# A change to a kernel

A Trainium2 kernel in raw Bass. Each change is traced through the code before it is run; then its result is given, and at the end why.

## The inputs

From the reference program:

~~~python
D_MODEL = 2048
BATCH = 1
SEQ = 256
DEPTH = 1
N_MIXERS = 2
N_HEADS = 16
HEAD_DIM = 128
N_KV_GROUPS = 4
HEADS_PER_GROUP = N_HEADS // N_KV_GROUPS
CMP_BLOCK = 32
CMP_STRIDE = 16
CMP_HIDDEN = 2 * HEAD_DIM
SEL_BLOCK = 64
SEL_TOPK = 16
WINDOW = 512
Q_BLOCK = 128
N_GATES = 3
KV_WIDTH = N_KV_GROUPS * HEAD_DIM
NSA_IN_COLS = N_HEADS * HEAD_DIM + 6 * KV_WIDTH + N_GATES * N_HEADS
REL_BUCKETS = 32
REL_MAX_DIST = 128
SSM_GROUP = 16
SSM_GROUPS = D_MODEL // SSM_GROUP
SSM_STATE = 64
D_FF = ((8 * D_MODEL + 2) // 3 + 255) // 256 * 256
N_NSA_LAYERS = (DEPTH + N_MIXERS - 1) // N_MIXERS
N_S5_LAYERS = DEPTH // N_MIXERS
RMS_EPS = 1e-6
NEG_INF = -1e30
FORCE_SCORE = 1e9
MIX_WIDTH = D_MODEL
BLOCK = 128
EPS = 1e-6
SWA_HEADS = 16
SWA_KV_HEADS = 2
SWA_HEAD_DIM = 64
SWA_GROUP = SWA_HEADS // SWA_KV_HEADS
WINDOW_2 = 128
MLA_HEADS = 8
MLA_Q_RANK = 384
MLA_KV_RANK = 128
MLA_NOPE_DIM = 128
MLA_ROPE_DIM = 64
MLA_V_DIM = 128
MLA_QK_DIM = MLA_NOPE_DIM + MLA_ROPE_DIM
def setup_inputs(seed=0):
    out = dict(first_inputs(seed))
    for name, value in second_inputs(seed + 1).items():
        if name != "x":
            out[name + "_2"] = value
    return out
def setup_inputs(seed=0):
    import zlib
    import numpy as np
    out = dict(_drawn_inputs(seed))
    spreads = {}
    factors = {'mix_norm_g': 7.388,
     'ffn_norm_g': 4.024,
     'final_norm_g': 2.806,
     'cmp_pos_k': 8.0,
     'b_mod_2': 3.729,
     'attn_norm_g_2': 8.0,
     'swa_sinks_2': 45.867,
     'rel_bias_2': 3.033,
     'mla_q_norm_g_2': 8.0,
     'mla_kv_norm_g_2': 8.0,
     'mlp_norm_g_2': 6.159,
     'final_norm_g_2': 7.775}
    for name, (base, spread) in spreads.items():
        noise = np.random.default_rng([zlib.crc32(name.encode()), seed]).standard_normal(out[name].shape)
        drawn = base * np.exp(spread * noise) if base else spread * noise
        out[name] = __import__('jax').numpy.asarray(drawn.astype(out[name].dtype))
    for name, factor in factors.items():
        out[name] = (out[name] * factor).astype(out[name].dtype)
    return out
~~~

## The kernel

This version passes the check below. Parts that the changes do not touch are left out, as marked.

~~~python
import math
from collections import deque
import numpy as np
import concourse.bass as bass
from concourse import mybir
F32 = mybir.dt.float32
F32R = mybir.dt.float32r
ALU = mybir.AluOpType
ACT = mybir.ActivationFunctionType
AX_X = mybir.AxisListType.X
S = 256
D = 2048
KT = D // 128
FF1 = 5632
FF2 = 8192
NEG = -1e30
EPS = 1e-6
NRAW = 4
KB = 1024
BASE = 16 * KB + 128
IN_NAMES = [
    "x", "rel_bias", "mix_norm_g", "ffn_norm_g", "final_norm_g", "nsa_w_in", "nsa_w_out",
# ... lines 23 to 32 left out
    def onehot(dist, far):
        t = np.zeros((33, len(dist)), np.float32)
        for i, d in enumerate(dist):
            if 0 <= d < far:
                t[bucket[d], i] = 1.0
            else:
                t[32, i] = 1.0
        return t
# ... lines 41 to 54 left out
WIDE = [("w", 0, 0, 0, 2 * S), ("w", 128, 1, 0, 2 * S)]
TOK512 = [("t0", 0, 0, 0, 512), ("t1", 0, 1, 0, 512)]
CMP = [("c", 0, 0, 0, 256)]
class Plan:
    def __init__(self):
        self.slabs, self.chunks, self.parts, self.order = [], [], [], []
        self.loads = []
        self.bank_turn = {}
        self.bank_count = {b: 0 for b in range(4, 8)}
    def slab(self, kind, arg, w, row0, kts, c0, ncol, groups, x, per=None, base=0, cols=None):
        per = per or max(1, min(8, 2048 // ncol))
        s = dict(tail={("down1z", 12): 1, ("out2", 12): 1, ("down2z", 12): 2}.get((kind, arg), 0), i=len(self.slabs), kind=kind, arg=arg, w=w, row0=row0, kts=kts, c0=c0, nc=ncol,
                 groups=groups, x=x, base=base, cols=cols or slice(c0, c0 + ncol), reg=len(self.slabs) % 2)
        s["list"] = [(s, k, min(per, kts - k), k + per >= kts) for k in range(0, kts, per)]
        self.slabs.append(s)
        return s
    def queue(self, *together):
        for i in range(max(len(s["list"]) for s in together)):
            for s in together:
                if i < len(s["list"]):
                    n = len(self.chunks)
                    _, _, nk, last = s["list"][i]
                    self.chunks.append(s["list"][i])
                    h = nk if nk == 4 and s["groups"] is WIDE else (nk + 1) // 2
                    for a, z in ((0, h), (h, nk)):
                        if z > a:
                            self.parts.append((n, a, z))
                    s["end"] = len(self.parts)
    def chain(self, chunks):
        for c in chunks:
            n = len(self.chunks)
            self.chunks.append(c)
            h = c[2] // 2
            whole = c[2] == 4 and (c[1] > 4 or c[1] == 4 and c[0]["arg"] == 1)
            self.parts += [(n, 0, 4)] if whole else [(n, 0, h), (n, h, c[2])]
    def mix(self, some, others):
        pairs = zip([c for s in some for c in s["list"]], [c for s in others for c in s["list"]])
        self.chain([c for pair in pairs for c in pair])
    def uses(self, unit, *banks):
        for b in banks:
            self.bank_turn[unit, b] = self.bank_count[b]
            self.bank_count[b] += 1
    def put(self, *unit):
        self.order.append(unit)
XTILES = [(0, 2), (2, 4), (4, 8), (8, 12), (12, 16)]
XSPLIT = {(0, 2): 2, (1, 2): 3, (0, 4): 4}
XLOAD = {0: [0], 1: [1], 3: [2], 5: [3], 6: [4]}
STEP_FIRST = (86, 110, 418)
BANKS_OF = {"toep": (5, 7), "gates": (5,), "kcc": (4,), "vcc": (5,), "cscore": (6,), "cturn": (6,), "cmpturn": (4,),
            "scores": (4, 5), "turn": (6,), "values": (7,), "vrows": (5,), "xturn": (4, 5), "rowcast": (6,)}
def make_plan():
    P = Plan()
    slab, queue, put = P.slab, P.queue, P.put
    w = "nsa_w_in"
    nsa = {kind: [slab(kind, i, w, 0, KT, c + 256 * i, 256, WIDE, "h1") for i in range(2)]
           for kind, c in (("kc", 2048), ("vc", 2560), ("ks", 3072), ("kw", 4096))}
    nsa["vs"] = slab("vs", 0, w, 0, KT, 3584, 512, TOK512, "h1")
# ... lines 112 to 130 left out
    nsa_end = len(P.parts)
    def down(kind, w, row0, kts, x, pair=False):
        new = [slab(kind, 4 * i, w, row0, kts, 512 * i, 512, TOK512, x) for i in range(4)]
        if pair:
            queue(new[0], new[1])
        else:
            queue(new[0])
            queue(new[1])
        queue(new[2])
        queue(new[3])
        return new
    out1 = down("out1", "nsa_w_out", 0, KT, "h2", True)
    out1_end = len(P.parts)
    ffn1, P.down1_end = [], []
# ... lines 145 to 153 left out
        P.down1z_up = len(P.parts)
# ... lines 155 to 159 left out
    W = "w_in_2"
# ... lines 161 to 165 left out
                  cols=[*range(1664, 1856), *range(1824, 1856), *range(1792, 1824)])
    queue(sl_qa[0], sl_qa[1])
    for s in (sl_ka, sl_qa[2], sl_qa[3], sl_cq, sl_ckv):
        queue(s)
    in2_end = len(P.parts)
    def uq_columns(j):
        nope = [192 * h + c for h in (2 * j, 2 * j + 1) for c in range(128)]
        rope = [192 * h + 128 + c for h in (2 * j, 2 * j + 1) for c in range(64)]
        return nope + rope
    uq = [slab("uq", j, "w_uq_2", 0, 3, 0, 384,
               [("f", 0, 0, 0, S), ("f", 128, 0, 256, S), ("f", 256, 1, 0, S)], "cq", per=3,
               cols=uq_columns(j))
          for j in range(4)]
    ukv = [slab("ukv", j, "w_ukv_2", 0, 1, 512 * j, 512,
                [("f", 0, 0, 0, S), ("f", 256, 0, 256, S), ("v0", 0, 1, 0, 256), ("v1", 0, 1, 256, 256)], "ckv", per=1)
           for j in range(4)]
    for s in uq + ukv:
        queue(s)
    out2 = down("out2", "w_out_2", 0, KT, "h5", True)
    out2_end = len(P.parts)
    ffn2, P.down2_end = [], []
    for pi, (s0, n) in enumerate(((0, 12), (12, 10), (22, 10))):
        up = [slab("relu", j, "w_ff1_2", 0, KT, 256 * (s0 + j), 256, WIDE, "u6" if s0 + j < 2 else "h6",
                   per=4 if s0 + j < 2 else None)
              for j in range(n)]
        for j, s in enumerate(up):
            s["hid"] = 22 + s0 + j
# ... lines 193 to 200 left out
    P.chunk_at, P.laid, P.chunk_no = {}, {}, {}
    for n, (s, k, nk, _) in enumerate(P.chunks):
        P.chunk_no[s["i"], k] = n
        P.chunk_at[n] = P.laid.get(s["w"], 0)
        P.laid[s["w"]] = P.chunk_at[n] + 128 * nk * s["nc"]
    P.nsa_end, P.out1_end, P.ffn1_end, P.in2_end, P.out2_end = nsa_end, out1_end, ffn1_end, in2_end, out2_end
# ... lines 207 to 225 left out
    have = {"h1": 0, "h2": 0, "h3": 0, "h5": 0, "u4": 0, "u6": 0, "row": 0, "rstd": False}
    unscaled = []
    normed = {"h4": 0, "h6": 0}
    hooks, products = {}, []
    flushing = []
    gemvs = deque(("g", (p, j)) for p in range(6) for j in range(16))
    for r in range(2):
        gemvs.extend([("row", r), None] + [("s", 4 * r + i) for i in range(4)])
    def unit(*u):
        P.uses(u, *BANKS_OF.get(u[0], ()))
        if u[0] == "latent":
            P.uses(("sum", 3), 6)
        put(*u)
        if u[0] == "xturn" and u[1] == "h3":
            have["h3"] = u[2] + 4
        if u[0] == "rowcast":
            have["row"] = u[1]
            put("rowkeep", u[1])
        if u == ("rowcast", 0):
            have["rstd"] = True
            while unscaled:
                put("feat", unscaled.pop(0))
    def load(what, i):
        P.loads.append((what, i))
        put("load", len(P.loads) - 1)
        return len(P.loads) - 1
# ... lines 252 to 265 left out
    def step():
        u, done = side.popleft(), len(P.order)
        if u is None:
            return False
        if callable(u):
            u()
        else:
            unit(*u)
        return len(P.order) > done
    def flush_later():
        todo = later[:]
        later.clear()
        for u in todo:
            unit(*u)
    def tick():
        st["due"] += st["rate"]
        while st["due"] >= 1:
            st["due"] -= 1
            if side and step() and st["owing"]:
                st["owing"] = 2
        if st["owing"] == 2:
            st["owing"] = 0
            split()
    def drain():
        while side:
            step()
# ... lines 292 to 297 left out
        what, i = g
# ... lines 299 to 309 left out
    def make_u(x, m):
        assert have[x] == m
        put("usplit", x, m)
        have[x] = m + 2
    def make_norm(x):
        put("prod", x, normed[x])
        products.append((x, normed[x]))
        normed[x] += 1
    def parts_of_products(name):
        for p in products:
            put(name, *p)
        if name == "low":
            products.clear()
    def hook(s, kx, f, *a):
        hooks.setdefault((s["i"], kx), []).append((f, a))
    def x_ready(s, k):
# ... lines 326 to 339 left out
    def row_half(s, h):
        put("half", s["i"], h)
        if s["kind"] == "down1z":
            put("gainhalf", s["arg"], h)
        else:
            put("sqhalf", 2 if s["kind"] == "out2" else 3, s["arg"], h)
# ... lines 346 to 401 left out
    def make_first(x):
        put("prod", x, 0)
        make_u("u" + x[1], 12)
        make_u("u" + x[1], 14)
        products.append((x, 0))
        normed[x] = 1
    def keep():
        st["kept"] += 1
# ... lines 410 to 447 left out
    P.part_of = part_of
    step_first = set(STEP_FIRST)
    def split_or_step():
        if st["split"] in step_first:
            step_first.discard(st["split"])
            st["owing"] = 1
        else:
            split()
    def run_chunk():
# ... lines 457 to 512 left out
        while st["credit"] >= 1:
            st["credit"] -= 1
            next_gemv()
    def run(*ss):
        for _ in range(sum(len(s["list"]) for s in ss)):
            run_chunk()
# ... lines 519 to 546 left out
    P.split_no, P.put_no = {}, {}
    hl_end = {"h2": nsa_end, "h5": in2_end}
    def hl_free(x, k):
        return hl_end[x] - (3 - k // 4 if x == "h2" else 0)
    P.hl_free = hl_free
    def flush(x):
        while got[x] and st["parts"] >= hl_free(x, got[x][0]):
            ks = [got[x].pop(0)]
            while got[x] and len(ks) < 4 and got[x][0] // 4 == ks[0] // 4:
                ks.append(got[x].pop(0))
            for k in ks:
                P.split_no[x, k] = st["splits"] + 1
            st["splits"] += 1
            if x == "h2":
                P.h2_splits = st["splits"]
            put("hsplit", x, ks[0], len(ks))
            have[x] = ks[-1] + 1
    st["splits"] = st["puts"] = 0
    flushing.append("h2")
    def tiles(x, k):
        return [k] if x == "h2" or k < 8 else [2 * k - 8, 2 * k - 7]
    def attention(at, lo, n, last, x):
        for i in range(lo, n + 3 if last else n):
            if i >= 1:
                def s0(i=i):
                    if i - 1 < n and at + i > 1:
                        put("soft3", at + i - 1)
                    if i >= 2 and i - 2 < n:
                        unit("turn", at + i - 2, 0)
                side.append(s0)
            def s1(i=i):
                if i < n:
                    unit("scores", at + i)
                    put("soft1", at + i)
            side.append(s1)
            def s2(i=i):
                if 0 <= i - 2 < n:
                    unit("turn", at + i - 2, 1)
                if i < n:
                    put("soft2", at + i)
                    if at + i == 0:
                        put("soft3", 0)
            side.append(s2)
            if i >= 3:
                def s3(i=i):
                    unit("values", at + i - 3)
                    put("out", at + i - 3)
                    k = i - 3
                    if at + k == 27:
                        put("warm", 1)
                    own = tiles(x, k)
                    if st["parts"] >= hl_free(x, own[0]) and (x == "h2" or k >= 8):
                        flush(x)
                        st["puts"] += 1
                        P.put_no[at + k] = st["puts"]
                        have[x] = own[-1] + 1
                    else:
                        got[x] += own
                side.append(s3)
# ... lines 606 to 637 left out
    put("qrzero")
    run(sl_ka)
    st["rate"] = 0.8
    attention(16, 0, 8, False, "h5")
    run(*sl_qa[2:4])
    run(sl_cq)
    run(sl_ckv)
    flush("h5")
    later.append(("latent",))
    hook(uq[2], 1, put, "swap", 0)
    hook(uq[3], 1, put, "rope", 0)
    hook(ukv[0], 0, put, "swap", 1)
    hook(out2[0], 1, put, "rope", 1)
    run(*uq)
    drain()
    run(*ukv)
    st["rate"] = 1.5
    attention(16, 8, 12, True, "h5")
    run(out2[0], out2[1])
    run(out2[2], out2[3])
    for up, dn in ffn2:
        run(*up)
        run(*dn)
    assert st["cursor"] == len(P.chunks) and not side and not later and not hooks
    return P
class Waits:
    def __init__(self, e):
        self.e, self.seen = e, {}
    def wait_ge(self, sem, v):
        if v > self.seen.get(sem.num, 0):
            self.seen[sem.num] = v
            self.e.wait_ge(sem, v)
def build(nc, A, out):
    P = make_plan()
    ORDER, SLABS, CHUNKS, PARTS = P.order, P.slabs, P.chunks, P.parts
# ... lines 673 to 679 left out
    def sem(name):
        return nc.alloc_semaphore(name)
    def sb(name, shape, dt=F32, offset=None):
        size = int(np.prod(shape[1:])) * 4
        if offset is None:
            offset = at[0]
            at[0] += (size + 31) // 32 * 32
        return nc.alloc_sbuf_tensor_at("m_" + name, shape, dt, offset=offset)
# ... lines 688 to 707 left out
    SK = sb("SK", [128, 8, 4])
# ... lines 709 to 725 left out
    X = sb("X", [128, 2, D], offset=big_at)
    HL = sb("HL", [128, KT, 2, S], F32R)
    HI, LO = HL[:, :, 0, :], HL[:, :, 1, :]
    RAW = [sb(f"RAW{i}", [128, 2048]) for i in range(NRAW)]
    WHI = [sb(f"WHI{i}", [128, 1024], F32R) for i in range(4)]
    WLO = [sb(f"WLO{i}", [128, 1024], F32R) for i in range(4)]
    acc_at = at[0]
    CROW = sb("CROW", [128, D])
    U = at[0]
    assert U + 76 * KB <= 229344, (U, 229344 - U)
    def un(name, shape, kb, dt=F32):
        return sb(name, shape, dt, offset=U + int(kb * KB))
    OH = un("OH", [33, 768], 16)
    R16a = un("R16a", [16, 384], 24)
    qT = un("qT", [128, 16, S], 0)
# ... lines 741 to 745 left out
    Vpad = un("Vpad", [128, 16, 128], 48)
    glT = un("glT", [128, S], 56)
    PcT = un("PcT", [128, 4, S], 56)
# ... lines 749 to 752 left out
    Z = un("Z", [128, 32, 60], 68)
    ZR = [un(f"ZR{i}", [128, 256], 60 + 4 * i) for i in range(2)]
    ZHL = [un(f"ZHL{i}", [128, 32, 2, 60], 32 * i, F32R) for i in range(2)]
# ... lines 756 to 758 left out
    HIDH = un("HIDH", [128, 24, S], 0, F32R)
    HIDL = un("HIDL", [128, 24, S], 24, F32R)
    H3 = un("H3", [128, KT, 2, S], 0, F32R)
    H3H, H3L = H3[:, :, 0, :], H3[:, :, 1, :]
    HXH = un("HXH", [128, 8, S], 32, F32R)
    HXL = un("HXL", [128, 8, S], 40, F32R)
    SA = [un(f"SA{i}", [128, 4, S], 48 + 4 * i) for i in range(2)]
    HT = [un(f"HT{i}", [128, 4, S], 56 + 4 * i) for i in range(2)]
    JUNKX = un("JUNKX", [128, D], 48)
    GROW = un("GROW", [128, D], 64)
    JUNK = un("JUNK", [128, 512], 72)
    GATED = un("GATED", [128, 2, 512], 72)
    XG = un("XG", [128, 2, D], 0)
    XGT = un("XGT", [128, KT, S], 16)
# ... lines 773 to 775 left out
    CQH = un("CQH", [128, 4, S], 16, F32R)
    CQL = un("CQL", [128, 4, S], 20, F32R)
# ... lines 778 to 787 left out
    CSQ = sb("CSQ", [128, 4, S], offset=big_at + 8 * KB)
    qnT = sb("qnT", [128, 8, S], offset=big_at)
    qrT = un("qrT", [128, 4, S], 56)
    KR = un("KR", [128, S], 60)
    knT = un("knT", [128, 8, S], 32)
    vb = un("vb", [128, 2, 1024], 40)
    YROW = un("YROW", [128, 2, D], 48)
# ... lines 795 to 797 left out
    region = [nc.alloc_psum_tensor(f"region{i}", [128, 2, 512], F32) for i in range(2)]
    bank = {i: nc.alloc_psum_tensor(f"bank{i}", [128, 512], F32) for i in range(4, 8)}
    ss = bank[6][:, 0:S]
    shift_rows = [nc.dram_tensor(n, [D], F32, kind="Internal").ap() for n in ("shift_in2", "shift_up2")]
    gate_rows = [nc.dram_tensor(n, [D], F32, kind="Internal").ap() for n in ("gate_out2", "gate_down2")]
    toep = [nc.dram_tensor(n, [16, 384], F32, kind="Internal").ap() for n in ("toepA", "toepB")]
    cols, bmod, posT = consts[:, 0:100], consts[:, 100:196], consts[:, 196:260]
# ... lines 805 to 823 left out
    b_out = {b: sem(f"b_out{b}") for b in range(4, 8)}
# ... lines 825 to 827 left out
    a_std, a_norm, a_sumsq, a_lat, a_vb, a_put, a_store = [sem(n) for n in (
        "a_std", "a_norm", "a_sumsq", "a_lat", "a_vb", "a_put", "a_store")]
    v_set, v_h1, v_feat, v_scaled, v_lo, v_x, v_mod, v_rstd, v_vzero, v_pc0, v_cmp, v_cp = [sem(n) for n in (
        "v_set", "v_h1", "v_feat", "v_scaled", "v_lo", "v_x", "v_mod", "v_rstd", "v_vzero", "v_pc0", "v_cmp", "v_cp")]
    v_nm, v_sk, v_step, v_p, v_hsplit, v_h3, v_hid, v_hidlo, v_ht, v_norm, v_gained, v_stat, v_spread = [sem(n) for n in (
        "v_nm", "v_sk", "v_step", "v_p", "v_hsplit", "v_h3", "v_hid", "v_hidlo", "v_ht", "v_norm", "v_gained", "v_stat", "v_spread")]
    v_gates, v_sinks, v_latlo, v_rope, v_gmul, v_yg, v_store = [sem(n) for n in (
        "v_gates", "v_sinks", "v_latlo", "v_rope", "v_gmul", "v_yg", "v_store")]
    a_zhi, a_cright, a_gelu, v_zlo = [sem(n) for n in ("a_zhi", "a_cright", "a_gelu", "v_zlo")]
    v_z = sem("v_z")
    a_rowsq = sem("a_rowsq")
    v_warm, p_warm = sem("v_warm"), sem("p_warm")
    a_gl, a_gates, v_gsum, v_hidv = [sem(n) for n in ("a_gl", "a_gates", "v_gsum", "v_hidv")]
    free_sem = {0: r_out[0], 1: r_out[1], "x": v_x}
    def halves(s):
        return [region[s["reg"]][:, b, :] for b in range(2)]
    def left(s):
        return region[s["reg"]][:, :, 0:S]
    def right(s):
        return region[s["reg"]][:, :, S:2 * S]
    def stacked(u, n):
        return WHI[u % 4][:, 0:96 * n].rearrange("p (k a n) -> p k a n", k=n, a=2)
    def by_token(t, n):
        a = t[:, :]
        return bass.AP(tensor=a.tensor, offset=a.offset, ap=[list(a.ap[0]), [0, n], [1, S]])
    def spread(a, n):
        return bass.AP(tensor=a.tensor, offset=a.offset, ap=[list(d) for d in a.ap] + [[0, n]])
    def from_right(a, first, n, jump=1):
        return bass.AP(tensor=a.tensor, offset=a.offset + first, ap=[list(d) for d in a.ap[:-1]] + [[-jump, n]])
    def block_sums(half):
        return bank[4][:, 256:496].rearrange("p (m h c) -> p m h c", m=2, h=2)[:, :, half, :]
    def two(b):
        return b[:, :].rearrange("p (m s) -> p m s", m=2)
    def name_slab(kind, arg=0):
        return next(s for s in SLABS if s["kind"] == kind and s["arg"] == arg)
    def freed(kind, arg=0):
        s = name_slab(kind, arg)
        return free_sem[s["free"][0]], s["free"][1]
    def ready(kind, arg=0):
        s = name_slab(kind, arg)
        return v_feat, s["feat"]
    def turn_no(unit, b):
        return P.bank_turn[unit, b]
    def filled(unit, b):
        return P.bank_turn[unit, b] + 1
    def head_tile(i):
        return ("h2", i) if i < 16 else ("h5", i - 16 if i < 24 else 2 * (i - 24) + 8)
    def unit_of(x, k):
        return k if x == "h2" else 16 + k if k < 8 else 24 + (k - 8) // 2
    def turned(i, br):
        return 2 * i + br + 1
    def tensor_program(e):
        w = Waits(e)
        w.wait_ge(v_set, 1)
        for _ in range(7):
# ... lines 883 to 886 left out
        e.matmul(bank[7][:, :], WLO[3][:, 0:128], WLO[3][:, 0:512], start=True, stop=True).then_inc(p_warm, 1)
        def bank_empty(unit, b):
            w.wait_ge(b_out[b], turn_no(unit, b))
        def tile_of(s, kx):
# ... lines 891 to 893 left out
            elif x == "h1":
                w.wait_ge(a_h1, kx + 1)
                w.wait_ge(v_h1, kx + 1)
                xh, xl = HI[:, kx, :], LO[:, kx, :]
            elif x in ("h2", "h5"):
                if (x, kx) in P.split_no:
                    w.wait_ge(a_hsplit, P.split_no[x, kx])
                    w.wait_ge(v_hsplit, P.split_no[x, kx])
                else:
                    w.wait_ge(b_out[7], filled(("values", unit_of(x, kx)), 7))
                xh, xl = HI[:, kx, :], LO[:, kx, :]
            elif x == "h3":
                w.wait_ge(b_out[4 + kx % 4 // 2], filled(("xturn", "h3", kx // 4 * 4), 4 + kx % 4 // 2))
                xh, xl = H3H[:, kx, :], H3L[:, kx, :]
            elif x in ("u4", "u6"):
                w.wait_ge(a_u, kx // 2 + (1 if x == "u4" else 9))
                w.wait_ge(v_u, kx // 2 + (1 if x == "u4" else 9))
                xh, xl = HI[:, kx, :], LO[:, kx, :]
            elif x in ("h4", "h6"):
# ... lines 913 to 1013 left out
        def scores(i):
# ... lines 1015 to 1035 left out
            else:
                j = i - 24
                w.wait_ge(*freed("ukv", j))
                for par in range(2):
                    for blk, o, n in ((0, 0, 128), (1, 128, 256)):
# ... lines 1041 to 1043 left out
                for blk, o, n in ((0, 0, 128), (1, 128, 256)):
                    for par in range(2):
                        rows = slice(64 * par, 64 * par + 64)
                        mm = e.matmul(bank[4 + par][:, o:o + n], qrT[rows, j, 128 * blk:128 * blk + 128], KR[rows, 0:n],
                                      start=False, stop=True, skip_group_check=True)
                mm.then_inc(p_scores, 1)
                return
            for br, kT in enumerate((ksT, kwT)):
                for blk, bk, o, n in ((0, bank[4], 128 * br, 128), (1, bank[5], 256 * br, 256)):
                    mm = e.matmul(bk[:, o:o + n], qT[:, i, 128 * blk:128 * blk + 128], kT[:, g, 0:n], start=True, stop=True,
                                  skip_group_check=True)
            mm.then_inc(p_scores, 1)
        def turn(i, br):
            q = (i if i < 16 else i - 16) % 3
            sp = SP1[q] if i < 16 else SP2[q]
            w.wait_ge(v_p, i + 1)
            w.wait_ge(b_out[6], turn_no(("turn", i, br), 6))
            for dst, src in ((0, 512 + 128 * br), (128, 256 * br), (256, 256 * br + 128)):
                tp = e.transpose(bank[6][:, dst:dst + 128], sp[:, src:src + 128], ident[:, :])
            tp.then_inc(p_turn, 1)
        def values(i):
            local = i if i < 16 else i - 16
            pt = (PT1 if i < 16 else PT2)[local % 2]
            o = bank[7]
            bank_empty(("values", i), 7)
            mm = []
            if i < 16:
                g = i // 4
                w.wait_ge(*freed("vs"))
                w.wait_ge(*freed("vw"))
                w.wait_ge(b_out[5], filled(("vcc",), 5))
                w.wait_ge(b_out[6], filled(("turn", i, 1), 6))
                mm.append((o[:, 0:S], Vpad[:, i, :], PcT[:, g, :]))
                v = [lambda k, t=t: t[:, k, 128 * g:128 * g + 128] for t in (vs, vw)]
            elif i < 24:
                w.wait_ge(b_out[5], filled(("vrows",), 5))
                w.wait_ge(b_out[6], filled(("turn", i, 1), 6))
                for k, c in ((0, 0), (1, 128)):
                    for par in range(2):
                        out_rows = slice(64 * par, 64 * par + 64)
                        ins = e.matmul(o[out_rows, c:S], Vb[:, (i - 16) // 4, k, :], pt[:, par, 2 * c:S + c],
                                       start=k == 0, stop=k == 1, skip_group_check=True)
                ins.then_inc(p_values, 1)
                return
            else:
                w.wait_ge(b_out[6], filled(("turn", i, 1), 6))
                for par in range(2):
                    c = 128 * (2 * (i - 24) + par)
                    e.matmul(o[:, S * par:S * par + S], vb[:, 0, c:c + 128], pt[:, par, 0:256], start=par == 0, stop=False,
                             skip_group_check=True)
                    ins = e.matmul(o[:, S * par + 128:S * par + S], vb[:, 1, c:c + 128], pt[:, par, 256:384], start=False, stop=True,
                                   skip_group_check=True)
                ins.then_inc(p_values, 1)
                return
            for br, vv in enumerate(v):
                mm.append((o[:, 0:S], vv(0), pt[:, br, 0:256]))
                mm.append((o[:, 128:S], vv(1), pt[:, br, 256:384]))
            for j, (dst, lhs, rhs) in enumerate(mm):
                ins = e.matmul(dst, lhs, rhs, start=j == 0, stop=j == len(mm) - 1, skip_group_check=True)
            ins.then_inc(p_values, 1)
        def rows_turned(which, m0, halves=(0, 1)):
            src = XG if which == "h4" else X
            for h in halves:
                w.wait_ge(*quarter(which, m0, h))
            bank_empty(("xturn", which, m0), 4)
            bank_empty(("xturn", which, m0), 5)
            for i in range(4):
                for h in halves:
                    m = m0 + i
                    tp = e.transpose(bank[4 + i // 2][:, S * (i % 2) + 128 * h:S * (i % 2) + 128 * h + 128],
                                     src[:, h, 128 * m:128 * m + 128], ident[:, :])
            if 1 in halves:
                tp.then_inc(p_xturn, 1)
        tail_first = None
        for name, *arg in ORDER:
# ... lines 1119 to 1177 left out
            elif name == "cscore":
                g, = arg
                w.wait_ge(b_out[4], filled(("kcc",), 4))
                w.wait_ge(*ready("q", 2 * g + 1))
                bank_empty(("cscore", g), 6)
# ... lines 1183 to 1212 left out
    def quarter(which, m0, h):
        if which == "h4":
            return v_gained, m0 // 2 + h + 1
        return v_x, name_slab("out1" if which == "h3" else "out2", m0)["x0"] + h + 1
    def tiles_free(x, m):
        s = name_slab("down1z" if x == "u4" else "out2", 12)
        return next(P.part_of[n, m + 1 - k][0] + 1 for n, (t, k, nk, _) in enumerate(CHUNKS) if t is s and k <= m + 1 < k + nk)
    def tiles_used(x, c):
        return part_end[P.chunk_no[name_slab(*(("qa", 1) if x == "h4" else ("relu", 1)))["i"], 4 * c]]
    def turned_no(which, m0):
        return {"h3": 0, "h4": 4, "h6": 8}[which] + m0 // 4 + 1
    def hid_buffers_free(w, s):
        h = s["hid"]
        if h < 12:
            w.wait_ge(p_part, P.out1_end)
        elif h < 22:
            w.wait_ge(p_part, P.down1_end[0])
        elif h < 34:
            w.wait_ge(p_part, P.out2_end)
        else:
            w.wait_ge(p_part, P.down2_end[0 if h < 44 else 1])
    def hid_tiles(s):
        k = 2 * s["arg"]
        if s["kind"] == "relu":
            return HIDH[:, k:k + 2, :], HIDL[:, k:k + 2, :]
        return (HI[:, k:k + 2, :], LO[:, k:k + 2, :]) if k < 16 else (HXH[:, k - 16:k - 14, :], HXL[:, k - 16:k - 14, :])
    def quarter_of(pair, h):
        return pair[h % 4 // 2][:, 2 * (h % 2):2 * (h % 2) + 2, :]
    def feat_tiles(s):
        k = 2 * s["arg"]
        return {"kc": kcT, "vc": vcT, "ks": ksT, "kw": kwT, "q": qT, "qa": qaT}[s["kind"]][:, k:k + 2, :]
    def softmax_parts(i):
        return [(br if blk else 2 + br, 256 * br if blk else 512 + 128 * br, 128 * (blk + 1), br, blk)
                for br in range(2) for blk in (1, 0)]
    def unit_buffers(i):
        local = i if i < 16 else i - 16
        return local, (SP1 if i < 16 else SP2)[local % 3], stat[:, local % 3, :, :]
    def raw_of(what, index):
        n = load_no[what, index]
        return RAW[n % NRAW], l_raw[n % NRAW], 16 * (n // NRAW + 1)
    load_no = {x: n for n, x in enumerate(P.loads)}
    def sum_read(r):
        return b_out[6], filled(("sum", r), 6)
    out_rows = out[0].rearrange("(t p) d -> p t d", p=128)
    def scalar_program(e):
# ... lines 1258 to 1261 left out
        e.activation(spare[:, :], ones[:, 0:1], ACT.Square)
        def root(dst, src, n):
            return e.activation(dst, src, ACT.Sqrt, bias=epsc[:, 0:1], scale=1.0 / n)
        def evac(s):
# ... lines 1266 to 1327 left out
            elif kind == "ukv":
                j = s["arg"]
                w.wait_ge(b_out[4], filled(("scores", 23), 4))
                w.wait_ge(v_rstd, 3)
                for t in range(2):
# ... lines 1333 to 1335 left out
        for u in ORDER:
            name, *arg = u
            if name == "h1":
# ... lines 1339 to 1341 left out
                for m in range(*XTILES[i]):
                    e.activation(HI[:, m, :], xT[:, m, :], ACT.Copy, scale=g_mix[:, m:m + 1]).then_inc(a_h1, 1)
            elif name == "split" and arg[1] == "hi":
                u, _ = arg
# ... lines 1346 to 1369 left out
            elif name == "swap":
                i, = arg
                w.wait_ge(*freed("uq", 2 * i + 1))
                w.wait_ge(v_shift, 8)
                for p in range(0, 128, 32):
# ... lines 1375 to 1388 left out
            elif name == "gates":
                w.wait_ge(b_out[5], filled(("gates",), 5))
                w.wait_ge(v_rstd, 1)
                for b in range(2):
# ... lines 1393 to 1415 left out
            elif name == "gelu":
                kv, = arg
                w.wait_ge(b_out[4], filled(("cmpturn", kv), 4))
                src = dst = hidT[:, kv, :, :]
                if kv == 1:
                    w.wait_ge(v_hidv, 1)
                    src, dst = src.rearrange("p k (g c) -> p k g c", g=4), hidV[:, :, :, 0:15]
                e.activation(dst, src, ACT.Gelu_apprx_tanh).then_inc(a_gelu, 1)
            elif name == "kcc":
                w.wait_ge(p_kcc, 1)
# ... lines 1426 to 1432 left out
            elif name == "cturn":
                g, = arg
                w.wait_ge(p_cturn, g + 1)
                e.activation(PcT[:, g, :], bank[6][:, 0:256], ACT.Copy).then_inc(b_out[6], 1)
            elif name == "soft2":
                i, = arg
# ... lines 1439 to 1454 left out
                    w.wait_ge(p_part, slab_end["cmp1"])
                e.activation(pt[:, br, :], bank[6][:, 0:384], ACT.Copy).then_inc(b_out[6], 1)
            elif name == "out":
                i, = arg
                w.wait_ge(p_values, i + 1)
                if i in P.put_no:
                    w.wait_ge(p_part, P.hl_free(*head_tile(i)))
                    m = head_tile(i)[1]
                    if i < 24:
                        e.activation(HI[:, m, :], bank[7][:, 0:S], ACT.Copy).then_inc(a_put, 1)
                    else:
                        e.activation(HI[:, m:m + 2, :], two(bank[7]), ACT.Copy).then_inc(a_put, 1)
                else:
                    dst = qT[:, i, :] if i < 16 else qaT[:, i - 16, :]
                    e.activation(dst, bank[7][:, 0:S], ACT.Copy).then_inc(b_out[7], 1)
            elif name == "hsplit":
                x, k, n = arg
                w.wait_ge(b_out[7], filled(("values", unit_of(x, k + n - 1)), 7))
                w.wait_ge(p_part, P.hl_free(x, k))
                src = qT if x == "h2" else qaT
                e.activation(HI[:, k:k + n, :], src[:, k:k + n, :], ACT.Copy).then_inc(a_hsplit, 1)
            elif name == "usplit":
                x, m = arg
                w.wait_ge(b_out[4 + m % 4 // 2], filled(("xturn", "h" + x[1], m // 4 * 4), 4 + m % 4 // 2))
                w.wait_ge(p_part, tiles_free(x, m))
                e.activation(HI[:, m:m + 2, :], XGT[:, m:m + 2, :], ACT.Copy).then_inc(a_u, 1)
            elif name == "qshift":
                i, = arg
# ... lines 1483 to 1559 left out
            elif name == "norm":
# ... lines 1561 to 1563 left out
                for i in range(4):
                    m = 4 * c + i
                    sh = mod[:, m:m + 1] if x == "h4" else mod[:, 48 + m:49 + m]
                    e.activation(HI[:, m, :], HT[c % 2][:, i, :], ACT.Identity, bias=sh).then_inc(a_norm, 1)
            elif name == "warm":
                e.activation(spare[:, :], epsc[:, :], ACT.Sqrt)
# ... lines 1570 to 1598 left out
    def vector_program(e):
# ... lines 1600 to 1608 left out
        def step(ins):
            ins.then_inc(v_step, 1)
            n_step[0] += 1
        def stepped():
            w.wait_ge(v_step, n_step[0])
# ... lines 1614 to 1712 left out
        for u in ORDER:
# ... lines 1714 to 1791 left out
            elif name == "rope":
                i, = arg
                own = slice(2 * i, 2 * i + 2)
                w.wait_ge(l_rope, 48)
                w.wait_ge(*freed("uq", 2 * i + 1))
                w.wait_ge(v_rope, i + 1)
                e.tensor_tensor(ropeQ[:, :, :], qrT[:, own, :], by_token(cosT, 2), ALU.mult)
# ... lines 1799 to 1808 left out
            elif name == "zsplit":
                kv, = arg
                w.wait_ge(v_z, kv + 1)
                w.wait_ge(a_zhi, kv + 1)
                e.tensor_tensor(ZHL[kv][:, :, 1, :], Z[:, :, :], ZHL[kv][:, :, 0, :].bitcast(F32), ALU.subtract).then_inc(v_zlo, 1)
            elif name == "cmpturn":
                kv, = arg
# ... lines 1816 to 1821 left out
            elif name == "vzero":
                w.wait_ge(p_part, slab_end["cmp1"])
                e.memset(Vpad[:, :, :], 0.0).then_inc(v_vzero, 1)
                e.memset(Pc[:, :, :, :], 0.0).then_inc(v_pc0, 1)
            elif name == "vput":
# ... lines 1827 to 1833 left out
            elif name == "cscore":
# ... lines 1835 to 1846 left out
                ins.then_inc(b_out[6], 1)
                w.wait_ge(b_out[6], filled(u, 6))
                e.tensor_reduce(c4[:, 0, 0, :], pv[0], AX_X, ALU.max)
                step(e.tensor_reduce(c4[:, 0, 1, :], pv[1], AX_X, ALU.max))
# ... lines 1851 to 1853 left out
                for b in range(2):
                    e.tensor_tensor(pv[b], pv[b], spread(c4[:, 1, b, :], ncm[b]), ALU.subtract).then_inc(v_cmp, 1)
                for b in range(2):
                    w.wait_ge(a_cexp, 2 * g + b + 1)
# ... lines 1858 to 1871 left out
            elif name == "soft1":
# ... lines 1873 to 1889 left out
                for j, o, n, br, blk in softmax_parts(i):
# ... lines 1891 to 1905 left out
                    elif not by_branch and br == 1:
                        ins.then_inc(b_out[5 if blk else 4], 1)
                w.wait_ge(b_out[5 if by_branch else 4], filled(("scores", i), 5 if by_branch else 4))
                e.tensor_scalar(stt[:, 1, :], stt[:, 0, :], -1.0, None, ALU.mult).then_inc(v_nm, 1)
                if 16 <= i < 24:
# ... lines 1911 to 1925 left out
                for j, o, n, br, blk in softmax_parts(i):
                    ins = e.tensor_scalar(sp[:, o:o + n], sp[:, o:o + n], stt[:, 3, j:j + 1], None, ALU.mult)
                ins.then_inc(v_p, 1)
            elif name == "out":
                i, = arg
                if i in P.put_no:
                    m = head_tile(i)[1]
                    w.wait_ge(a_put, P.put_no[i])
                    if i < 24:
                        e.tensor_tensor(LO[:, m, :], bank[7][:, 0:S], HI[:, m, :].bitcast(F32),
                                        ALU.subtract).then_inc(b_out[7], 1)
                    else:
                        e.tensor_tensor(LO[:, m:m + 2, :], two(bank[7]), HI[:, m:m + 2, :].bitcast(F32),
                                        ALU.subtract).then_inc(b_out[7], 1)
            elif name == "hsplit":
                x, k, n = arg
                w.wait_ge(b_out[7], filled(("values", unit_of(x, k + n - 1)), 7))
                w.wait_ge(p_part, P.hl_free(x, k))
                w.wait_ge(a_hsplit, P.split_no[x, k])
                src = qT if x == "h2" else qaT
                e.tensor_tensor(LO[:, k:k + n, :], src[:, k:k + n, :], HI[:, k:k + n, :].bitcast(F32),
                                ALU.subtract).then_inc(v_hsplit, 1)
            elif name == "xturn":
                which, m0 = arg
                if which == "h3":
                    w.wait_ge(p_xturn, turned_no(which, m0))
# ... lines 1952 to 2046 left out
            elif name == "usplit":
                x, m = arg
                w.wait_ge(a_u, m // 2 + (1 if x == "u4" else 9))
                e.tensor_tensor(LO[:, m:m + 2, :], XGT[:, m:m + 2, :], HI[:, m:m + 2, :].bitcast(F32), ALU.subtract).then_inc(v_u, 1)
            elif name == "qfix":
                i, = arg
                dst = qaT[:, 2 * i:2 * i + 2, :]
                w.wait_ge(*freed("qa", i))
                w.wait_ge(b_out[6], filled(("rowcast", 2), 6))
                e.tensor_tensor(dst, dst, by_token(rstd, 2), ALU.mult).then_inc(v_qfix, 1)
            elif name == "ufix":
                s = SLABS[arg[0]]
                i, h = s["arg"], s["hid"]
                sa = quarter_of(SA, h)
                w.wait_ge(r_out[s["reg"]], s["free"][1])
                w.wait_ge(b_out[6], filled(("rowcast", 3), 6))
                e.tensor_tensor(sa, sa, by_token(rstd, 2), ALU.mult).then_inc(v_ufix, 1)
            elif name == "urelu":
# ... lines 2065 to 2081 left out
            elif name == "prod":
                x, c = arg
                base, r = (0, 2) if x == "h4" else (16, 3)
                w.wait_ge(b_out[6], filled(("rowcast", r), 6))
                for b in (4, 5):
                    w.wait_ge(b_out[b], filled(("xturn", x, 4 * c), b))
                if c < 2:
                    w.wait_ge(a_hid, 22)
# ... lines 2090 to 2096 left out
            elif name == "low":
                x, c = arg
                base, sh = (0, 0) if x == "h4" else (16, 48)
                for i in range(4):
                    m = 4 * c + i
                    w.wait_ge(a_norm, base + m + 1)
                    e.scalar_tensor_tensor(LO[:, m, :], HT[c % 2][:, i, :], mod[:, sh + m:sh + m + 1],
                                           HI[:, m, :].bitcast(F32), ALU.add, ALU.subtract).then_inc(v_norm, 1)
            elif name == "store":
                h, = arg
# ... lines 2107 to 2122 left out
        def row_of(a):
            return bass.AP(tensor=a.tensor, offset=a.offset, ap=[[0, 128], [1, D]])
        def from_table(t, h0, n):
            return bass.AP(tensor=t.tensor, offset=t.offset + 1 + h0 * 384, ap=[[1, 128], [384, n], [1, 256]])
# ... lines 2127 to 2183 left out
    def chunk_of(t, first, cells):
        return bass.AP(tensor=t.tensor, offset=t.offset + first, ap=[[cells, 128], [1, cells]])
    def sync_program(e):
        w = Waits(e)
        for n, (what, index) in enumerate(P.loads):
# ... lines 2189 to 2228 left out
        def _(e):
            tensor_program(e)
        @block.scalar
        def _(e):
            scalar_program(e)
        @block.vector
        def _(e):
            vector_program(e)
        @block.gpsimd
        def _(e):
            gpsimd_program(e)
        @block.sync
        def _(e):
            sync_program(e)
def lay_out(inputs):
# ... lines 2244 to 2247 left out
    P = make_plan()
# ... lines 2249 to 2273 left out
def kernel(**inputs):
# ... lines 2275 to 2279 left out
    A = {}
    for name, a in arrays.items():
        A[name] = nc.dram_tensor(f"in_{name}", a.shape, F32, kind="ExternalInput").ap()
    out = nc.dram_tensor("out_y", (1, S, D), F32, kind="ExternalOutput").ap()
# ... lines 2284 to 2287 left out
~~~

## The check

Each version is built for the chip and then run in the instruction-level simulator with its race detector on. The run must end, and the outputs must be finite and agree with the reference within bounds. A version can fail by a data race, a semaphore race, a deadlock, NaN or inf, wrong values, a read of memory that it has not written, or a refusal by the build. The simulator fills memory that was never written with NaN and refuses most reads of bytes that still belong to an earlier tile.

## Change 1, to the kernel above

~~~diff
--- before.py
+++ after.py
@@ -232,7 +232,7 @@
     for r in range(2):
         gemvs.extend([("row", r), None] + [("s", 4 * r + i) for i in range(4)])
     def unit(*u):
-        P.uses(u, *BANKS_OF.get(u[0], ()))
+        P.uses(u, *(() if u[0] == "values" and u[1] < 16 and u[1] % 2 else BANKS_OF.get(u[0], ())))
         if u[0] == "latent":
             P.uses(("sum", 3), 6)
         put(*u)
@@ -838,6 +838,7 @@
     a_rowsq = sem("a_rowsq")
     v_warm, p_warm = sem("v_warm"), sem("p_warm")
     a_gl, a_gates, v_gsum, v_hidv = [sem(n) for n in ("a_gl", "a_gates", "v_gsum", "v_hidv")]
+    b_odd = sem("b_odd")
     free_sem = {0: r_out[0], 1: r_out[1], "x": v_x}
     def halves(s):
         return [region[s["reg"]][:, b, :] for b in range(2)]
@@ -870,6 +871,10 @@
         return P.bank_turn[unit, b]
     def filled(unit, b):
         return P.bank_turn[unit, b] + 1
+    def result_bank(i):
+        return bank[4][:, S:2 * S] if i < 16 and i % 2 else bank[7][:, 0:S]
+    def result_read(i):
+        return (b_odd, i // 2 + 1) if i < 16 and i % 2 else (b_out[7], filled(("values", i), 7))
     def head_tile(i):
         return ("h2", i) if i < 16 else ("h5", i - 16 if i < 24 else 2 * (i - 24) + 8)
     def unit_of(x, k):
@@ -900,7 +905,7 @@
                     w.wait_ge(a_hsplit, P.split_no[x, kx])
                     w.wait_ge(v_hsplit, P.split_no[x, kx])
                 else:
-                    w.wait_ge(b_out[7], filled(("values", unit_of(x, kx)), 7))
+                    w.wait_ge(*result_read(unit_of(x, kx)))
                 xh, xl = HI[:, kx, :], LO[:, kx, :]
             elif x == "h3":
                 w.wait_ge(b_out[4 + kx % 4 // 2], filled(("xturn", "h3", kx // 4 * 4), 4 + kx % 4 // 2))
@@ -1050,7 +1055,8 @@
                 return
             for br, kT in enumerate((ksT, kwT)):
                 for blk, bk, o, n in ((0, bank[4], 128 * br, 128), (1, bank[5], 256 * br, 256)):
-                    mm = e.matmul(bk[:, o:o + n], qT[:, i, 128 * blk:128 * blk + 128], kT[:, g, 0:n], start=True, stop=True,
+                    mm = e.matmul(bk[:, o:o + n], qT[:, i, 128 * blk:128 * blk + 128], kT[:, g, 0:n],
+                                  start=blk == 1 or i % 2 == 1 or i < 4, stop=True,
                                   skip_group_check=True)
             mm.then_inc(p_scores, 1)
         def turn(i, br):
@@ -1065,7 +1071,8 @@
             local = i if i < 16 else i - 16
             pt = (PT1 if i < 16 else PT2)[local % 2]
             o = bank[7]
-            bank_empty(("values", i), 7)
+            if i >= 16 or i % 2 == 0:
+                bank_empty(("values", i), 7)
             mm = []
             if i < 16:
                 g = i // 4
@@ -1073,7 +1080,12 @@
                 w.wait_ge(*freed("vw"))
                 w.wait_ge(b_out[5], filled(("vcc",), 5))
                 w.wait_ge(b_out[6], filled(("turn", i, 1), 6))
-                mm.append((o[:, 0:S], Vpad[:, i, :], PcT[:, g, :]))
+                o = result_bank(i)
+                if i % 2 == 0:
+                    w.wait_ge(b_odd, i // 2)
+                    for h in (i, i + 1):
+                        rows = slice(32 * (h % 4), 32 * (h % 4) + 32)
+                        e.matmul(result_bank(h), Vpad[rows, h, :], PcT[rows, g, :], start=True, stop=False, skip_group_check=True)
                 v = [lambda k, t=t: t[:, k, 128 * g:128 * g + 128] for t in (vs, vw)]
             elif i < 24:
                 w.wait_ge(b_out[5], filled(("vrows",), 5))
@@ -1099,12 +1111,13 @@
                 mm.append((o[:, 0:S], vv(0), pt[:, br, 0:256]))
                 mm.append((o[:, 128:S], vv(1), pt[:, br, 256:384]))
             for j, (dst, lhs, rhs) in enumerate(mm):
-                ins = e.matmul(dst, lhs, rhs, start=j == 0, stop=j == len(mm) - 1, skip_group_check=True)
+                ins = e.matmul(dst, lhs, rhs, start=i >= 16 and j == 0, stop=j == len(mm) - 1, skip_group_check=True)
             ins.then_inc(p_values, 1)
         def rows_turned(which, m0, halves=(0, 1)):
             src = XG if which == "h4" else X
             for h in halves:
                 w.wait_ge(*quarter(which, m0, h))
+            w.wait_ge(b_odd, 8)
             bank_empty(("xturn", which, m0), 4)
             bank_empty(("xturn", which, m0), 5)
             for i in range(4):
@@ -1461,15 +1474,15 @@
                     w.wait_ge(p_part, P.hl_free(*head_tile(i)))
                     m = head_tile(i)[1]
                     if i < 24:
-                        e.activation(HI[:, m, :], bank[7][:, 0:S], ACT.Copy).then_inc(a_put, 1)
+                        e.activation(HI[:, m, :], result_bank(i), ACT.Copy).then_inc(a_put, 1)
                     else:
                         e.activation(HI[:, m:m + 2, :], two(bank[7]), ACT.Copy).then_inc(a_put, 1)
                 else:
                     dst = qT[:, i, :] if i < 16 else qaT[:, i - 16, :]
-                    e.activation(dst, bank[7][:, 0:S], ACT.Copy).then_inc(b_out[7], 1)
+                    e.activation(dst, result_bank(i), ACT.Copy).then_inc(result_read(i)[0], 1)
             elif name == "hsplit":
                 x, k, n = arg
-                w.wait_ge(b_out[7], filled(("values", unit_of(x, k + n - 1)), 7))
+                w.wait_ge(*result_read(unit_of(x, k + n - 1)))
                 w.wait_ge(p_part, P.hl_free(x, k))
                 src = qT if x == "h2" else qaT
                 e.activation(HI[:, k:k + n, :], src[:, k:k + n, :], ACT.Copy).then_inc(a_hsplit, 1)
@@ -1932,14 +1945,14 @@
                     m = head_tile(i)[1]
                     w.wait_ge(a_put, P.put_no[i])
                     if i < 24:
-                        e.tensor_tensor(LO[:, m, :], bank[7][:, 0:S], HI[:, m, :].bitcast(F32),
-                                        ALU.subtract).then_inc(b_out[7], 1)
+                        e.tensor_tensor(LO[:, m, :], result_bank(i), HI[:, m, :].bitcast(F32),
+                                        ALU.subtract).then_inc(result_read(i)[0], 1)
                     else:
                         e.tensor_tensor(LO[:, m:m + 2, :], two(bank[7]), HI[:, m:m + 2, :].bitcast(F32),
                                         ALU.subtract).then_inc(b_out[7], 1)
             elif name == "hsplit":
                 x, k, n = arg
-                w.wait_ge(b_out[7], filled(("values", unit_of(x, k + n - 1)), 7))
+                w.wait_ge(*result_read(unit_of(x, k + n - 1)))
                 w.wait_ge(p_part, P.hl_free(x, k))
                 w.wait_ge(a_hsplit, P.split_no[x, k])
                 src = qT if x == "h2" else qaT
~~~

### Trace

1. Hunks in order.
   - `unit`: odd `values` units below 16 no longer take a turn of bank 7.
   - `b_odd` is a new semaphore.
   - `result_bank(i)` is bank 4 columns 256:512 for odd i below 16, else bank 7 columns 0:256. `result_read(i)` is `(b_odd, i//2+1)` or the `b_out[7]` count.
   - `tile_of`: the wait for a put tile uses `result_read`.
   - `scores`: bank 4 matmuls of even i from 4 up lose `start=True`.
   - `values`: odd i drops `bank_empty` on bank 7. Even i waits `b_odd >= i//2` and issues two K=32 matmuls, for i and i+1. The remaining matmuls of i below 16 have `start=False`.
   - `rows_turned`: adds `w.wait_ge(b_odd, 8)`.
   - Scalar and vector `out` and `hsplit` use the new bank and semaphore.

2. Counts of bank 7. Even heads 0,2,..,14 take turns 0 to 7, and head 16 takes turn 8. Odd i now has no `bank_turn` entry for bank 7. Does a printed line still look one up? `bank_empty(("values", i), 7)` is guarded by `i >= 16 or i % 2 == 0`, and `tile_of` and both `hsplit` branches go through `result_read`. No printed lookup fails. Left-out lines cannot be judged.

3. Count of `b_odd`. `out(1)` brings 1, `out(3)` 2, `out(15)` 8. `values(0)` waits 0, `values(2)` waits 1, `values(14)` waits 7, and the turned rows wait 8. Increments come from ScalarE when the head is not put and VectorE when it is. Can two be pending together? `values(2k+2)` waits for k+1 before `values(2k+3)` can finish, so each increment precedes the next result. The count is unambiguous.

4. Packed compressed products. The old operand was `Vpad[:, i, :]` over 128 rows against `PcT[:, g, :]`; the new one takes rows 32*(h%4) to +32. For i=0 the rows are 0:32 and 32:64; for i=2 they are 64:96 and 96:128. Starts 0/32/64/96 are legal row positions per the Trainium skill's TensorE page. The two different row tiles write banks 7 and 4, not one bank, so that page's row-tile collision does not arise between them. `vzero` zeroes the tile and `vput`, which is partly left out, fills it; whether each head has only its own 32 rows filled is not visible. Head i+1 has the same g as i, and the waits for `vcc` and turn precede both.

5. Written bits in bank 4. The order from `attention` in step j is `soft3(j-1)`, `turn(j-2,0)`, `scores(j)`, `soft1(j)`, `turn(j-2,1)`, `soft2(j)`, `values(j-3)`, `out(j-3)`. Step 3 runs `scores(3)` with start, then `values(0)` opens bank 7 for head 0 and bank 4 for head 1. The start clears the bits of the whole bank and sets them for 256:512. Step 4 runs `scores(4)`: with start it would clear the bits of head 1's partial sum, but it is `start=False`. Columns 0:128 and 128:256 have clear bits, so both overwrite. Then `values(1)` adds at 256:512. Step 5 runs `scores(5)` with start, when no group is open in bank 4. Middle trip: `values(6)` at step 9, `scores(10)` without start, `values(7)`. Last: `values(14)`, no score, `values(15)`. The accumulation is sound.

6. Later matmuls of odd heads. `values(1)` writes `o[:, 0:S]` on the 256-column slice and then `o[:, 128:S]`, thus bank columns 256:512 and 384:512, inside the bank. Bits were set by the early K=32 product. Even heads do likewise in bank 7, whose start follows `bank_empty`.

7. Can PE write bank 4 while VectorE reads scores from it? Step 4: `scores(4)` fills 0:256 and increments `p_scores`. VectorE's `soft1(4)` reads bank 4 and increments `b_out[4]` at the end. PE continues with `turn(2,1)`, which waits `v_p >= 3` and the previous bank 6 reader, ScalarE's copy of `turn(2,0)`. Then `values(1)` waits for `vs`, `vw`, `vcc`, and `filled(("turn", 1, 1), 6)`, the previous step's copy. Neither needs `soft1(4)`. `v_p >= 3` is `soft3(2)`, which precedes `soft1(4)` on VectorE. So no wait on `b_out[4]` for `scores(4)` exists before `values(1)` writes bank 4 at 256:512. The columns are disjoint, but bank and quadrants are equal. The Trainium skill's PSUM page says a collision is by bank × 32-partition quadrant, disjoint columns included. The same holds for `values(0)` against `soft1(3)`, since its only new wait is `b_odd >= 0`.

8. Could an earlier bank discipline cover it? In the former code `values` touched only bank 7, guarded by `bank_empty`, so its missing order against `soft1` was harmless. The new hunk brings `w.wait_ge(b_odd, i // 2)` alone, which counts readers of 256:512 and not readers of 0:256.

9. The opposite direction: `out(1)` on ScalarE reads bank 4 256:512 after `p_values`. The next PE users are `turn(3,0)`, waiting `v_p >= 4` and ScalarE's copy of `turn(2,1)`, and then `scores(5)`, writing bank 4. ScalarE's queue has `turn(2,1)`, `soft2(4)`, `out(1)`, so the copy precedes `out(1)`. `scores(5)` waits for bank 4's turn, which is `soft1(4)` on VectorE. `soft3(3)` depends on `soft2(3)`, also before `out(1)`. Thus `out(1)` has no printed ordering ahead of `scores(5)`. The left-out top of `scores` is unchanged by the diff and cannot name the new `b_odd`; whether chunk waits interpose is not visible. A second bank overlap stands open.

10. `hsplit` waits only for the last unit. For units 0 to 3 it waits `b_odd >= 2`, given by `out(3)` on ScalarE, after `out(2)` on the same strict FIFO queue. VectorE also waits `a_hsplit`. This place closes.

11. `rows_turned` reuses all of banks 4 and 5, including 256:512. `b_odd >= 8` together with bank 4's empty wait orders it after the last odd read.

12. Weighing. Counts, written bits and byte ranges hold. What does not hold is bank exclusion on bank 4: `values(1)` beside `soft1(4)`, and `scores(5)` beside `out(1)`, recurring for each odd head. Exact timing decides whether they meet, but nothing printed orders them, and bytes alone never overlap. The forecast is an unordered PSUM bank conflict, with a pass left open if the detector compares bytes only or timing keeps them apart.

Verdict before the run: it fails with a data race (chance of passing: 33 in 100).

### Result

The version failed with a data race.

~~~text
PsumBankConflict: PSUM bank conflict (core 0): DVE READ(bank4) and the earlier PE WRITE(bank4) both use PSUM bank 4, partitions 0-31, and nothing orders them: the earlier instruction is PE instruction #1169 and engine DVE is only synchronized with PE instructions through #1156.
Prior Instruction I-1593 :  PE Matmult out=[dt.float32@bank4_set+256:[[512, 128], [1, 256]]] in=[dt.float32@m_PcT_108_set+32768:[[1024, 32], [1, 256]], dt.float32@m_Vpad_106_set+65664:[[2048, 32], [1, 128]]] start_tensor_calc=True stop_tensor_calc=False tile_size=(32, 128) tile_position=(32, 0) 
Current Instruction I-16728 : DVE TENSOR_TENSOR_REDUCE_ADD_MAX out=[dt.float32@m_SP1_0_118_set+512:[[768, 128], [1, 128]], dt.float32@m_stat_71_set+2:[[72, 128], [1, 1]]] in=[dt.float32@bank4_set:[[512, 128], [1, 128]], dt.float32@m_biasA_105_set+895:[[4096, 128], [-1, 128]], -300000000000000000000000000000000000000, 1] isa_opcode=174 verify=True op_name=TENSOR_TENSOR_REDUCE_ADD_MAX rd1_en=True subdim=0 shape=CustomDveShape.TTSS imm2=0.0 row=2 perf_max=0 stateful=False 
~~~

## Trying a fix

Step 7 found this: PE #1169 is head 1's early product in `values(0)`, at `bank4_set+256`; the DVE read is `soft1(3)`. `values` must wait for bank 4's score readers. Step 9's converse, `scores` over an odd `out`, needs a `b_odd` wait.

~~~diff
--- before.py
+++ after.py
@@ -1054,4 +1054,5 @@
                 mm.then_inc(p_scores, 1)
                 return
+            w.wait_ge(b_odd, (i - 3) // 2)
             for br, kT in enumerate((ksT, kwT)):
                 for blk, bk, o, n in ((0, bank[4], 128 * br, 128), (1, bank[5], 256 * br, 256)):
@@ -1081,4 +1082,5 @@
                 w.wait_ge(b_out[5], filled(("vcc",), 5))
                 w.wait_ge(b_out[6], filled(("turn", i, 1), 6))
+                w.wait_ge(b_out[4], filled(("scores", min(i + 3, 15)), 4))
                 o = result_bank(i)
                 if i % 2 == 0:
~~~

`values(i)` follows `scores(i + 3)`, so its new wait covers the last score reader; heads 13 to 15 use score 15. `scores(5)` asks `b_odd` for 1 and `scores(15)` for 6, all produced earlier in `ORDER`, so no cycle appears. Negative counts are skipped by `Waits`. The remaining risk is wrong values if the rows that `vput` fills, which are left out, are not the 32 taken per head. A pass is likely. Chance of passing: 82 in 100.

The patched version passed the check.

The run confirms that the two waits together leave no reported bank conflict and that the outputs agree; it was not run on a chip. Neither wait was tested alone, so the need for the `b_odd` wait in `scores` is not proven. The patch cures the fault and keeps the odd results in `bank[4]`. It gives up overlap with `soft1(i + 3)`, and holds even heads' first `bank[7]` product too.

## Why change 1 failed

The deciding rule is in the message ("both use PSUM bank 4 ... nothing orders them") and in the Trainium skill's PSUM page: two engines may not use one bank × quadrant together, disjoint columns included.

Before the change these lines were protected by place: `values` wrote only `bank[7]`, behind `bank_empty(("values", i), 7)`. A chip would be exposed too: that page measures `PSUM_COLLISION`, wrong reads and status 1004 when the accesses overlap in time (not run).

The trace in hindsight. The forecast was right. Step 7 decided it, and step 8 gives why `b_odd` does not help. Step 2 is false: "Even heads 0,2,..,14 take turns 0 to 7, and head 16 takes turn 8" omits `"toep": (5, 7)`, which also takes turns of bank 7; its number of calls is not printed. Step 4 credits the row-tile collision to the TensorE page, but it stands on the PSUM page. Step 12's "recurring for each odd head" is too wide. `turn(15, 0)` waits `v_p >= 16`, which `soft3(15)` brings after `soft1(15)`, and it comes before `values(14)` on TensorE, so head 15's writes to bank 4 were already ordered after the score reads. The converse pairs end with `scores(15)` beside `out(11)`, since no score of these heads follows `out(13)` or `out(15)`. The possible second fault, `scores(5)` against `out(1)` in step 9, partly rests on the left-out top of `scores` and is not settled, since the patched version adds a wait there and no run left out that wait alone. The pass of the patched version bears out steps 5 and 6 on the written bits and answers what step 4 left open: the 32 rows taken per head give values within bounds. Step 10 closes `hsplit` by ScalarE's queue order; those lines are unchanged in the patched version, and the check reported nothing there. The failing result settles step 12's doubt: between two engines in PSUM the detector goes by bank and quadrant, not bytes.

To carry over. When a change moves a matmul result into unused columns of a PSUM bank that another engine reads, check that each access to the new columns is ordered, one way or the other, against other engines' accesses to that bank in the same quadrants. A semaphore counting only readers of the new columns does not by itself order the new write against the readers of the old ones.
